# A change to a kernel

A Trainium2 kernel in raw Bass. Each change is traced through the code before it is run; then its result is given, and at the end why.

## The inputs

From the reference program:

~~~python
D_MODEL = 1024
BATCH = 1
SEQ = 512
DEPTH = 2
N_EVEN = (DEPTH + 1) // 2
N_ODD = DEPTH // 2
HGRN_HEADS = 4
HGRN_DK = 128
HGRN_DV = 128
HGRN_QK_WIDTH = HGRN_HEADS * HGRN_DK
HGRN_V_WIDTH = HGRN_HEADS * HGRN_DV
HGRN_CHUNK = 32
S5_WIDTH = D_MODEL // 2
S5_GROUP = 16
S5_GROUPS = S5_WIDTH // S5_GROUP
S5_STATE = 64
EVEN_PROJ = 2 * HGRN_QK_WIDTH + 2 * HGRN_V_WIDTH + S5_WIDTH
EVEN_MIX = HGRN_V_WIDTH + S5_WIDTH
GDN_HEADS = 8
GDN_DK = 128
GDN_DV = 128
GDN_QK = GDN_HEADS * GDN_DK
GDN_V = GDN_HEADS * GDN_DV
GDN_CONV = 4
GDN_CHUNK = 64
ODD_PROJ = 2 * GDN_QK + 2 * GDN_V + 2 * GDN_HEADS
PEER_HEADS = 8
PEER_NKEYS = 128
PEER_EXPERTS = PEER_NKEYS * PEER_NKEYS
PEER_DKEY = 256
PEER_DHALF = PEER_DKEY // 2
PEER_TOPK = 16
PEER_BLOCK = 128
RMS_EPS = 1e-6
L2_EPS = 1e-6
kernel_name = 'hybrid_hgrn2_s5_gdn_peer'
~~~

The reference program's inputs, by name, type and shape:

~~~text
x: float32 [1, 512, 1024]
norm_mix_w: float32 [2, 1024]
norm_ffn_w: float32 [2, 1024]
norm_out_w: float32 [1024]
ev_in_w: float32 [1, 1024, 2560]
ev_out_w: float32 [1, 1024, 1024]
hgrn_lb: float32 [2, 512]
hgrn_gn_w: float32 [1, 128]
s5_a_re: float32 [1, 32, 64]
s5_a_im: float32 [1, 32, 64]
s5_log_dt: float32 [1, 32]
s5_b_re: float32 [1, 32, 64, 16]
s5_b_im: float32 [1, 32, 64, 16]
s5_c_re: float32 [1, 32, 16, 64]
s5_c_im: float32 [1, 32, 16, 64]
s5_d: float32 [1, 32, 16]
s5_glu_w: float32 [1, 512, 512]
od_in_w: float32 [1, 1024, 4112]
od_out_w: float32 [1, 1024, 1024]
gdn_conv_w: float32 [1, 4, 3072]
gdn_a_log: float32 [1, 8]
gdn_dt_bias: float32 [1, 8]
gdn_gn_w: float32 [1, 128]
peer_wq: float32 [2, 1024, 2048]
peer_sub_keys: float32 [2, 2, 128, 128]
peer_u: float32 [2, 16384, 1024]
peer_v: float32 [2, 16384, 1024]
~~~

## The kernel

This version passes the check below. Parts that the changes do not touch are left out, as marked.

~~~python
import math
from contextlib import ExitStack
import concourse.bass as bass
from concourse import mybir
F32 = mybir.dt.float32
I32 = mybir.dt.int32
U32 = mybir.dt.uint32
ALU = mybir.AluOpType
ACT = mybir.ActivationFunctionType
AX = mybir.AxisListType
P = 128
D = 1024
T = 512
DC = D // P
TT = T // P
# ... lines 16 to 20 left out
PH = 8
NK = 128
TOPK = 16
E = NK * NK
EPS = 1e-6
HGRN_SCALE = 128 ** -0.5
GDN_SCALE = 128 ** -0.5
TWO_PI_HI = 6.28125
# ... lines 29 to 36 stand in the diff
ROUTE_SLOT = 11
NSLOT = 4
SMALL = [("norm_w", 5 * DC), ("s5_are", ST), ("s5_aim", ST), ("s5_ldt", ST), ("s5_d", 4),
# ... lines 40 to 47 left out
class Chain:
    def __init__(self, eng, sem):
        self.eng, self.sem, self.base, self.k = eng, sem, 0, 0
    def link(self, ins):
        self.k += 1
        ins.then_inc(self.sem, 1)
        self.eng.wait_ge(self.sem, self.base + self.k)
# ... lines 55 to 61 stand in the diff
    return head_in_at(1, hd) + 5 if g else (-139, -132, -112, -100)[hd]
def state_at(g, st):
# ... lines 64 to 86 left out
def front_step(p):
# ... lines 88 to 103 stand in the diff
    todo = []
# ... lines 105 to 121 left out
    todo.sort()
    return todo
WROUND = [int(x[0] // TOPK) for x in weight_order()]
# ... lines 125 to 138 stand in the diff
    return [x[1:] for x in todo]
SIDE = {x: n for n, x in enumerate(side_order())}
SIDE_MM = {}
_n = 0
for _x in SIDE:
# ... lines 144 to 147 left out
class Paced:
    def __init__(self, start, steps):
        self.start, self.steps, self.due = start, steps, start
    def upto(self, now):
# ... lines 152 to 158 stand in the diff
            return ctx.enter_context(nc.sbuf_tensor(name, shape, dt))
        def sem(name):
            return ctx.enter_context(nc.semaphore(name))
        h = sb("h", [P, DC, T])
        wring = sb("wring", [P, NSLOT, DC, P])
        scr = sb("scr", [P, 4, T])
        consts = sb("consts", [P, NSMALL])
        ident = sb("ident", [P, P])
        mean_d = sb("mean_d", [P, P])
        mean_h = sb("mean_h", [P, P])
        ones = sb("ones", [P, P])
        maskc = sb("maskc", [P, P])
        mask32 = sb("mask32", [P, P])
# ... lines 172 to 178 stand in the diff
        ps += [ctx.enter_context(nc.psum_tensor(f"ps{i}", [P, T], F32)) for i in range(4, 8)]
        def region(at, *shape):
            n = 1
            for x in shape:
                n *= x
            assert at + n <= ARENA, (at, n)
            v = arena[:, at:at + n]
            if len(shape) == 2:
                return v.rearrange("p (a b) -> p a b", a=shape[0])
            if len(shape) == 3:
                return v.rearrange("p (a b c) -> p a b c", a=shape[0], b=shape[1])
            return v
# ... lines 191 to 256 left out
            return arena[:, at:at + 258].rearrange("p (w t) -> p w t", w=2)
# ... lines 258 to 274 stand in the diff
        kbT, qdT, vb, invT, negA, inv, lmT, xs, kbe, ktail = (region(31256 + T * i, T) for i in range(10))
        zT = region(36376, GH, GT)
        gstate = region(38424, GH, P)
        maskl = region(39448, 2, 7, P)
        vnew = region(41240, 2, P)
        hsq = [[region(40200 + T * i, T) for i in range(4)], [region(26112 + T * i, T) for i in range(4)],
# ... lines 281 to 288 stand in the diff
        z_w = [region(28160 + D * c, DC, P) for c in range(DC)]
# ... lines 290 to 297 stand in the diff
        def raw_in(i):
# ... lines 299 to 303 left out
        def tl(j):
            return slice(P * j, P * j + P)
        def own_tokens(gi):
            return slice(GT * (gi % 2), GT * (gi % 2) + GT)
        def rcol(i, n, dt=F32):
            return cols[:, i:i + n].bitcast(dt) if dt is not F32 else cols[:, i:i + n]
# ... lines 310 to 313 left out
        sel_a, sel_b = rcol(192, TOPK, U32), rcol(208, TOPK, U32)
        pos_a, pos_b = rcol(224, TOPK), rcol(240, TOPK)
        exp_a, exp_b = rcol(256, TOPK), rcol(272, TOPK)
# ... lines 317 to 326 stand in the diff
            "z_done", "bc_mm", "kb_ready", "gq_exp", "qd_ready", "msk_mm", "lm_exp", "kk_mm", "negA_ready",
            "eye_ready", "ktr_mm", "kt_ready", "vtr_mm", "vb_ready", "qk_mm", "att_ready", "x_mm", "xs_copied",
# ... lines 329 to 337 stand in the diff
            "dve_own", "act_own", "pool_own", "s5_theta", "s5_trig_exp", "s5_ctab", "s5_bu", "s5_xy",
            "s5_pr", "s5_y", "ab_ready", "ab_tr", "baw_ready", "k0_mm", "k0_ready", "s5_ysum", "s5_gelu", "s5_glu", "s5_sig", "mixu_ready",
            "lb_ready", "hg_f", "hg_q", "hg_ln", "hg_cum", "hg_exp", "hg_qk", "hg_kd", "hg_v", "hg_g",
# ... lines 341 to 348 stand in the diff
            return tab_t[:, i, 0:ST * w].rearrange("p (a b) -> p a b", a=ST)
        @block.sync
        def _(sp):
            sp.dma_start(consts[:, :], small).then_inc(s["small_loaded"], 16)
            sp.dma_start(h[:, :, own_tokens(0)], xT[:, :, own_tokens(0)]).then_inc(x_loaded[0], 16)
            def load(n):
# ... lines 355 to 357 left out
                sp.dma_start(wring[:, n % NSLOT, :, :], wall[WEIGHTS[n][2]]).then_inc(w_arrived[n % NSLOT], 16)
            for n in range(NSLOT):
                load(n)
            sp.dma_start(bw, s5_b).then_inc(s["bc_loaded"], 16)
            sp.dma_start(bT, s5_bt).then_inc(s["bc_loaded"], 16)
            sp.dma_start(cw[:, 0:2], s5_c).then_inc(s["bc_loaded"], 16)
            sp.dma_start(h[:, :, own_tokens(1)], xT[:, :, own_tokens(1)]).then_inc(x_loaded[1], 16)
            sp.dma_start(glu_w2[0], glu_w).then_inc(s["glu_loaded"], 16)
            for c in range(4):
                sp.dma_start(first_w[c], wall[20 + c]).then_inc(s["first_w"], 16)
            for n in range(NSLOT, len(WEIGHTS)):
                if n == 14:
                    sp.wait_ge(s["k0_ready"], 1)
                    for c in range(4, DC):
                        sp.dma_start(first_w[c], wall[20 + c]).then_inc(s["first_w"], 16)
                if WROUND[n] < 0:
                    load(n)
            def store(t):
                sp.wait_ge(s["tile_normed"], t - 1)
                sp.dma_start(out[:, :, P * (t - TT):P * (t - TT) + P], ysq).then_inc(s["out_stored"], 16)
            def load_z(chunks):
                for c in chunks:
                    sp.dma_start(z_w[c], wall[68 + c]).then_inc(s["z_loaded"], 16)
            for r in range(ROUNDS + 1):
# ... lines 382 to 392 left out
                if r == 7:
                    sp.wait_ge(s["e_mm"], 40)
                    sp.dma_start(glu_w2[1], glu_w).then_inc(s["glu_loaded"], 16)
                for n in range(NSLOT, len(WEIGHTS)):
                    if WROUND[n] == r:
                        load(n)
                t = (r - 10) // PH
                if r >= 42 and (r - 10) % PH == 0:
                    store(t)
            store(2 * TT - 1)
            sp.wait_ge(s["out_stored"], 16 * TT)
        @block.gpsimd
        def _(pool):
# ... lines 406 to 417 left out
            row = scr[:, 0, 0:P].bitcast(I32)
            col = scr[:, 0, P:2 * P].bitcast(I32)
# ... lines 420 to 452 stand in the diff
                    pool.wait_ge(s["xn_ready"], 2)
# ... lines 454 to 463 stand in the diff
                for k in range(DC):
# ... lines 465 to 475 left out
            def weights(stream, count, half, o, rhs, first=True):
                n = WSLOT[stream, count]
                if half == 0:
                    pe.wait_ge(w_arrived[n % NSLOT], 16 * (n // NSLOT + 1))
                for k in range(4 * half, 4 * half + 4):
                    mm = pe.matmul(o, wring[:, n % NSLOT, k, :], rhs[k], start=(first and k == 0),
                                   stop=(k == DC - 1), skip_group_check=True)
                if half:
                    mm.then_inc(s[stream], 1)
            side = ps[7]
            def side_free(key):
                if SIDE[key]:
                    pe.wait_ge(s["side_done"], SIDE[key])
            def query(gi, q, c):
                if c == 0:
                    side_free(("q", gi, q))
                    pe.wait_ge(s["xn_ready"], gi + 1)
# ... lines 493 to 495 left out
            def scores(gi, q):
# ... lines 497 to 500 left out
                mm.then_inc(s["side_mm"], 1)
            def to_rows(t, i):
                side_free(("x", t, i))
                if t == 0:
# ... lines 505 to 537 stand in the diff
            def finish(t, i):
                side_free(("hy", t, i))
                if i == 0:
                    pe.wait_ge(s["y_copied"], t + 1)
                if i < 2:
                    for k in range(4 * i, 4 * i + 4):
                        pe.matmul(side[:, tl(k % 4)], ycur[:, tl(k)], ident[:, :], start=(k % 4 == 0), stop=False,
                                  skip_group_check=True)
                        mm = pe.matmul(side[:, tl(k % 4)], ident[:, :], h[:, k, tl(t % TT)], start=False,
                                       stop=(k % 4 == 3), skip_group_check=True)
                else:
                    for k in range(DC):
                        mm = pe.matmul(side[:, 0:P], mean_d[:, :], ysq[:, k, :], start=(k == 0), stop=(k == DC - 1))
                mm.then_inc(s["side_mm"], 1)
# ... lines 552 to 580 left out
            def states(g):
# ... lines 582 to 611 left out
                def read_out(last):
# ... lines 613 to 615 left out
                    if group[0] % 4 == 0:
# ... lines 617 to 619 left out
                        pe.matmul(ps[3][:, 0:P], k0[:, q, :], by_pairs(q)[:, 0, :], start=True, stop=False,
                                  skip_group_check=True)
# ... lines 622 to 657 left out
            def head(g, hd):
# ... lines 659 to 664 left out
                for t in range(2):
                    mm = pe.matmul(b0[:, tl(t)], head_ke(g, hd)[:, tl(t)], Q[:, tl(t)], start=(t == 0), stop=(t == 1),
                                   skip_group_check=True)
# ... lines 668 to 836 left out
            def back(m, p):
# ... lines 838 to 874 left out
                for l in range(7):
# ... lines 876 to 881 left out
                    for j in range(4):
                        mm = pe.matmul(ps[2][:, tl(j)], negA[:, tl(j)], inv[:, tl(j)], start=(j == 0), stop=(j == 3),
                                       skip_group_check=True)
# ... lines 885 to 910 left out
                for j in range(4):
                    mm = pe.matmul(ps[3][:, tl(j)], kbe[:, tl(j)], invT[:, tl(j)], start=(j == 0), stop=(j == 3),
                                   skip_group_check=True)
                mm.then_inc(s["kc_mm"], 1)
                pe.wait_ge(s["vb_ready"], n + 1)
                for t in range(2):
# ... lines 917 to 924 left out
                    for e in range(2):
                        j = 2 * e + t
                        mm = pe.matmul(ps[2][:, tl(e)], invT[:, tl(j)], vb[:, tl(j)], start=True, stop=not state,
                                       skip_group_check=True)
# ... lines 929 to 949 left out
                    if t == 0 or m == 0:
                        for e in range(2):
                            j = 2 * e + t
                            mm = pe.matmul(ps[2][:, tl(2 + e)], ktail[:, tl(j)], vnew[:, e, :], start=True, stop=True,
                                           skip_group_check=True)
# ... lines 955 to 981 left out
            paced = [Paced(proj_at(g, ("u", 0)), u_rows(g)) for g in range(2)]
# ... lines 983 to 1002 left out
            first_rows(1, 1, range(2))
# ... lines 1004 to 1030 stand in the diff
                    for c in range(2):
                        if now - 1.5 * c in queries:
# ... lines 1033 to 1045 stand in the diff
        def _(act):
            own = Chain(act, s["act_own"])
            def squares(g):
                act.wait_ge(x_loaded[g], 16)
# ... lines 1050 to 1074 left out
            side = ps[7]
            def mark(ins):
                own.k += 1
                ins.then_inc(own.sem, 1)
            def settled():
                act.wait_ge(own.sem, own.base + own.k)
            def query(gi, q):
                act.wait_ge(s["q_mm"], (PH * gi + q) * 2 + 2)
                act.activation(pq, side[:, :].rearrange("p (c t) -> p c t", c=2), ACT.Copy).then_inc(s["side_done"], 1)
            def scores(gi, q):
                act.wait_ge(s["side_mm"], SIDE_MM["sc", gi, q])
                if gi:
                    act.wait_ge(s["ids_ready"], 2 * PH * (gi - 1) + PH + q + 1)
                act.activation(sc.rearrange("p (t g) k -> p t g k", t=2)[:, :, q, :],
# ... lines 1089 to 1112 stand in the diff
                    act.wait_ge(s["out_stored"], 16 * (t - TT))
                for i in range(2):
                    m = act.activation(ycur[:, T * i:T * i + T], ps[4 + i][:, :], ACT.Copy)
                m.then_inc(s["y_copied"], 1)
            def finish(t, i):
                act.wait_ge(s["side_mm"], SIDE_MM["hy", t, i])
                if i < 2:
                    src = side[:, :].rearrange("p (k t) -> p k t", k=4)
                    act.activation(h[:, 4 * i:4 * i + 4, tl(t % TT)], src, ACT.Copy)
                    act.activation(ysq[:, 4 * i:4 * i + 4, :], src, ACT.Square).then_inc(s["side_done"], 1)
                else:
                    if t >= 2:
                        act.wait_ge(s["tile_normed"], (1, 1, 2, 2, 3, 4)[t - 2])
                    root = trt[:, tl(t % 2)]
                    act.activation(root, side[:, 0:P], ACT.Ln, bias=eps_col).then_inc(s["side_done"], 1)
                    act.wait_ge(s["side_done"], SIDE["hy", t, i] + 1)
                    act.activation(root, root, ACT.Exp, scale=-0.5).then_inc(s["tile_root"], 1)
            def decay_rate():
                act.activation(na, small_in("ab")[:, 0:GH], ACT.Exp).then_inc(s["s5_trig_exp"], 1)
            def u_rows(g):
                for i in range(4):
                    yield proj_at(g, ("u", i)) - proj_at(g, ("u", 0)) + 3
                    act.wait_ge(s["e_mm"], PROJ_N[g, ("u", i)] + 1)
                    act.activation(uT[:, i, :], u_bank(g, i), ACT.Copy).then_inc(s["u_ready"], 1)
            def pair_weights():
                for i in range(2):
                    act.wait_ge(s["ab_tr"], i + 1)
                    act.activation(baw[:, i], ps[(2, 7)[i]][:, :].rearrange("p (q t) -> p q t", q=4),
                                   ACT.Copy).then_inc(s["baw_ready"], 1)
                yield 0
            def head_in(g, hd):
                n = 4 * g + hd
                b0, b1 = head_banks(g, hd)
                lo = slice(0, GT)
# ... lines 1147 to 1165 left out
            def head(g, hd):
# ... lines 1167 to 1169 left out
                lo = slice(0, GT)
# ... lines 1171 to 1361 left out
            paced = [Paced(proj_at(g, ("u", 0)), u_rows(g)) for g in range(2)]
# ... lines 1363 to 1371 left out
            for x in range(-360, 0):
                for part in paced:
                    part.upto(x / 2)
# ... lines 1375 to 1382 stand in the diff
            first_scores(1)
# ... lines 1384 to 1396 stand in the diff
                        finish(done, (2.5, 3.5, 5).index(k))
                    if k == 7.5 and r + 1 < ROUNDS:
                        soft(r + 1)
                    now = TOPK * r + k
                    if now - 3.5 in queries:
# ... lines 1402 to 1411 stand in the diff
                        part.upto(TOPK * r + k)
            y_rows(2 * TT - 1)
            for i in range(3):
                finish(2 * TT - 1, i)
        @block.vector
        def _(dve):
            own = Chain(dve, s["dve_own"])
            link = own.link
            tt, ts = dve.tensor_tensor, dve.tensor_scalar
            stt = dve.scalar_tensor_tensor
# ... lines 1422 to 1424 left out
            row = scr[:, 0, 0:P].bitcast(U32)
# ... lines 1426 to 1456 left out
            link(ts(t0, t0, -ROUND, None, ALU.add))
            link(stt(t1, t0, -TWO_PI_HI, th, ALU.mult, ALU.add))
            link(stt(t1, t0, -TWO_PI_LO, t1, ALU.mult, ALU.add))
# ... lines 1460 to 1473 stand in the diff
            link(tt(lbv, le[:, 0], lbm, ALU.mult))
            link(ts(oml, lbv, -1.0, 1.0, ALU.mult, ALU.add))
            ts(noml, oml, -1.0, None, ALU.mult).then_inc(s["lb_ready"], 1)
# ... lines 1477 to 1686 left out
            def mark(ins):
                own.k += 1
                ins.then_inc(own.sem, 1)
            def settled():
                dve.wait_ge(own.sem, own.base + own.k)
            def route(g):
# ... lines 1693 to 1727 left out
                dve.max(sel_v[:, 8:16], cand).then_inc(s["soft_in"], 1)
                yield
                dve.wait_ge(s["soft_in"], g + 1)
# ... lines 1731 to 1752 left out
                settled()
                for at, _, dst, _ in both:
                    m = dve.tensor_reduce(dst, at, AX.X, ALU.add)
# ... lines 1756 to 1799 stand in the diff
                if t < TT:
                    m, n, root, src, dst = t // 2, 2, trt, h[:, :, own_tokens(t // 2)], hm
                    if m:
                        dve.wait_ge(s["z_mm"], 8)
                else:
                    n, root, src, dst = 4, trt[:, tl(t % 2)], h[:, :, tl(t % TT)], ysq
                for i in range(4):
                    m = norm_apply(n, root, src, dst, (2 * i, 2 * i + 1))
                    if i < 3:
                        yield 7 + i
                m.then_inc(s["tile_normed"], 1)
            def masks():
                at = [zT[:, i // 2, P * (i % 2):P * (i % 2) + P] for i in range(7)]
                row, col, xr, sh = (x.bitcast(U32) for x in at[0:4])
# ... lines 1814 to 1937 left out
            def out_rows(gi):
                z = out_step(gi)
                for i in range(4):
                    yield 2 * z * i + z + 2
                    dve.wait_ge(s["o_mm"], 8 * gi + 2 * i - 6)
                    x = h[:, 2 * i:2 * i + 2, own_tokens(gi)]
                    tt(x, x, heads2(ps[i % 2][:, :]), ALU.add).then_inc(s["out_added"], 1)
# ... lines 1945 to 1947 left out
                dve.wait_ge(s["side_done"], SIDE["x", 2 * gi - 1, 1] + 1)
# ... lines 1949 to 1952 left out
                mm.then_inc(s["xn_ready"], 1)
            paced = [Paced(state_at(g, 0), states(g)) for g in range(2)]
            paced += [Paced(head_at(g, hd), head(g, hd)) for g in range(2) for hd in range(HG)]
            paced += [Paced(mixed_at(g), glu(g)) for g in range(2)]
            paced += [Paced(15 * TOPK + 2, masks())]
            paced += [Paced(TOPK * (PH * t + 9), tile_done(t)) for t in (1, 3, 4, 5, 6)]
            paced += [Paced(first_at(m), gates_in(m)) for m in range(2)]
            paced += [Paced(z_at(m, 0), z_in(m)) for m in range(1)]
            paced += [Paced(back_at(m, p), back(m, p)) for m in range(2) for p in range(4)]
            paced += [Paced(front_at(m, p), front(m, p)) for m in range(2) for p in range(4)]
            paced += [Paced(out_at(gi), out_rows(gi)) for gi in range(1, 4)]
            for x in range(-360, 0):
                for part in paced:
                    part.upto(x / 2)
            first_added(0)
# ... lines 1968 to 2002 stand in the diff
                pass
def host_layout(i):
# ... lines 2005 to 2009 left out
    def rows(w, c):
# ... lines 2011 to 2014 left out
    wall = np.concatenate([chunks(w) for w in (ev, f["ev_out_w"][0], f["peer_wq"][0], od[:, 0:4096],
# ... lines 2016 to 2039 left out
    }
    small = np.concatenate([parts[n].reshape(P, w) for n, w in SMALL], axis=1)
# ... lines 2042 to 2048 stand in the diff
    import concourse.bacc as bacc
    from concourse.bass_utils import run_bass_kernel_spmd
# ... lines 2051 to 2057 left out
    got = r.results[0]["out"]
    return got.transpose(2, 1, 0).reshape(1, T, D)
~~~

## The check

Each version is built for the chip and then run in the instruction-level simulator with its race detector on. The run must end, and the outputs must be finite and agree with the reference within bounds. A version can fail by a data race, a semaphore race, a deadlock, NaN or inf, wrong values, a read of memory that it has not written, or a refusal by the build. The simulator fills memory that was never written with NaN and refuses most reads of bytes that still belong to an earlier tile. The race detector takes semaphore waits and drains, with what follows from them, as order. Queue order serves between TensorE's matmuls and transposes, except in the row-tile case below; on another engine it does not order a compute instruction's write after an earlier compute instruction's read, whatever the distance. It also counts as data races, when nothing orders them, two engines on one PSUM bank and 32-partition quadrant, reads included; two matmuls from different row tiles of one tiling mode into one bank and quadrant; and two Pool instructions in which different Q7 cores both read or both write the same 16 partitions, the cores being counted from each operand's start partition. A wait on an engine's compute instruction covers its earlier compute instructions. Most reads of SBUF or PSUM bytes last written under another tensor's name are refused, padding included.

## Change 1, to the kernel above

~~~diff
--- before.py
+++ after.py
@@ -29,8 +29,9 @@
 TWO_PI_LO = 6.283185307179586 - 6.28125
 ROUND = 12582912.0
 LOWEST = -3.0e38
-NU = 6
-NV = 10
+NS = 8
+NS_LONG = 15
+PAIRS = 4
 HEADS = PH * TT
 GT = 2 * P
 ROUNDS = 2 * HEADS
@@ -55,7 +56,6 @@
 def query_at(gi, q):
     r = (-2, 10, 30, 46)[gi] + q
     return 16 * r + (5 if r % 8 == 1 and r > 8 else 2)
-ROWS_ROUND = {1: 6, 2: 15, 3: 22, 4: 31, 5: 38, 6: 47, 7: 54}
 def head_in_at(g, hd):
     return 13 + 25 * hd if g else (-167, -152, -119, -107)[hd]
 def head_at(g, hd):
@@ -88,16 +88,18 @@
     return 3 if p else 2.5
 def out_at(gi):
     return (0, 126, z_at(0, DC) + 2, back_at(1, 3) + 34)[gi]
-X_TURNS = [(11, 16, 1), (30, 32, 3), (46, 48, 5), (48, 56, 6), (56, 64, 7)]
-X_TURN = {r: n for n, (lo, hi, t) in enumerate(X_TURNS) for r in range(lo, hi)}
 LONG_FROM = 46 * TOPK
-def v_slot(at):
-    return at % NV if at < LONG_FROM else at % (2 * NV)
-V_BEFORE = {}
-_last = {}
+def slot_of(at):
+    return at % NS if at < LONG_FROM else (at - LONG_FROM) % NS_LONG
+SLOT_BEFORE, SLOT_USE = {}, {}
+_uses = {}
 for _i in range(ROUNDS * TOPK):
-    V_BEFORE[_i] = _last.get(v_slot(_i))
-    _last[v_slot(_i)] = _i
+    _held = _uses.setdefault(slot_of(_i), [])
+    SLOT_BEFORE[_i] = _held[-1] if _held else None
+    SLOT_USE[_i] = len(_held) + 1
+    _held.append(_i)
+def rows_at(t, i):
+    return TOPK * PH * t + (-1, -0.5, 0.5, 1)[i]
 def out_step(gi):
     return 1.5
 def weight_order():
@@ -125,14 +127,15 @@
 WEIGHTS = [x[2:] for x in weight_order()]
 WSLOT = {(x[0], x[1]): n for n, x in enumerate(WEIGHTS)}
 def side_order():
-    todo = [(-8, "q", 0, -1), (-7, "sc", 0, -1), (-6, "x", 0, 0), (-5, "x", 0, 1), (-4, "q", 0, 0), (-3, "sc", 0, 0),
+    todo = [(-8, "q", 0, -1), (-7, "sc", 0, -1), (-6, "x", 0, 0), (-5.5, "x", 0, 1), (-5, "x", 0, 2), (-4.5, "x", 0, 3),
+            (-4, "q", 0, 0), (-3, "sc", 0, 0),
             (-2, "q", 0, 1), (-1, "sc", 0, 1)]
     for gi in range(4):
         for q in range(PH):
             if gi or q > 1:
                 todo += [(query_at(gi, q) + 1.5, "q", gi, q), (query_at(gi, q) + 4.5, "sc", gi, q)]
     for t in range(1, 2 * TT):
-        todo += [(TOPK * ROWS_ROUND[t] + 10.5 + i, "x", t, i) for i in range(2)]
+        todo += [(rows_at(t, i), "x", t, i) for i in range(4)]
     for t in range(2 * TT):
         todo += [(TOPK * (PH * t + 9) + (2, 3, 4.5)[i], "hy", t, i) for i in range(3)]
     todo.sort()
@@ -152,7 +155,7 @@
         while self.due <= now:
             step = next(self.steps, None)
             self.due = math.inf if step is None else self.start + step
-def trunk(nc, xT, wall, glu_w, s5_b, s5_bt, s5_c, small, u_tab, v_tab, out):
+def trunk(nc, xT, wall, glu_w, s5_b, s5_bt, s5_c, small, uv_tab, out):
     ctx = ExitStack()
     with ctx:
         def sb(name, shape, dt=F32):
@@ -172,7 +175,7 @@
         iota16 = sb("iota16", [P, TOPK])
         cols = sb("cols", [P, 640])
         rt = sb("rt", [P, T])
-        sel = sb("sel", [P, 152])
+        sel = sb("sel", [P, 192])
         arena = sb("arena", [P, ARENA])
         xps = [ctx.enter_context(nc.psum_tensor(f"xps{i}", [P, 2, T], F32)) for i in range(2)]
         ps = [xps[i // 2][:, i % 2, :] for i in range(4)]
@@ -258,17 +261,20 @@
         def by_pairs(q):
             return uT[:, q, :].rearrange("p (t e) -> p e t", e=2)
         sc = region(0, 2 * PH, 2 * NK)
-        xtok = region(4096, 2, D)
+        xrep = region(4096, 2, D)
         ycur = region(6144, D)
         ysq = ycur.rearrange("p (k t) -> p k t", k=DC)
         xn = region(7168, DC, GT)
         pq = region(9216, 2, GT)
-        uring = region(9728, NU, D)
-        vring = region(15872, NV, D)
-        vring_more = region(28160, NV, D)
-        def v_rows(at):
-            n = v_slot(at)
-            return vring[:, n, :] if n < NV else vring_more[:, n - NV, :]
+        ring = region(9728, NS, 2 * D)
+        ring_more = region(28160, NS_LONG - NS, 2 * D)
+        def pair_row(at, part):
+            n = slot_of(at)
+            row = ring[:, n, :] if n < NS else ring_more[:, n - NS, :]
+            return row[:, D * part:D * part + D]
+        def whole_row(at):
+            n = slot_of(at)
+            return ring[:, n, :] if n < NS else ring_more[:, n - NS, :]
         hm = region(26112, DC, GT)
         raw = [region(28160 + 520 * i, 520) for i in range(3)]
         conv = [region(29720 + T * i, T) for i in range(3)]
@@ -281,8 +287,7 @@
                [kbT, qdT, vb, negA]]
         mix = [[mixh[:, j, :] for j in range(HG)] + [uT[:, j, :] for j in range(4)], [zT[:, k, :] for k in range(DC)]]
         lowm = mask32
-        wdiag = scr[:, 0, :].rearrange("p (n c) -> p n c", c=32)
-        spw, spi = scr[:, 1, 0:P], scr[:, 1, P:2 * P]
+        wdiag = scr[:, 0, :].rearrange("p (b j c) -> p b j c", b=PAIRS, j=2)
         cand = scr[:, 1, GT:T]
         hot2 = scr[:, 2, 0:GT].rearrange("p (a b) -> p a b", a=TOPK)
         hot = scr[:, 2, GT:T].rearrange("p (a b) -> p a b", a=TOPK)
@@ -290,8 +295,7 @@
         z_gate = [region(41496 + T * i, T) for i in range(2)]
         tails = scr[:, 3, 0:72].rearrange("p (i a b) -> p i a b", i=3, b=3)
         trt, nrt = rt[:, 0:GT], rt[:, GT:T]
-        m8, bsel = sel[:, 0:8], sel[:, 8:24]
-        place = sel[:, 24:152].rearrange("p (s c) -> p s c", s=4)
+        swap, place = sel[:, 0:P], sel[:, P:P + 64]
         na = cols[:, 16:24]
         dec_c, beta_c, kbe_c, tail_c, tot_c, g_c, gt0, gt1 = (
             cols[:, 480 + 16 * i:496 + 16 * i].rearrange("p (t h) -> p t h", t=2) for i in range(8))
@@ -317,10 +321,13 @@
         soft_e, soft_m, soft_s = rcol(288, TOPK), rcol(304, 1), rcol(305, 1)
         ids = [rcol(320 + 16 * i, TOPK, U32) for i in range(2)]
         gate = [rcol(352 + 16 * i, TOPK) for i in range(2)]
+        gate_hi = rcol(448, 8)
         dots = [rcol(384 + 16 * i, TOPK) for i in range(2)]
         gelu = [rcol(416 + 16 * i, TOPK) for i in range(2)]
-        wgt = rcol(448, TOPK)
-        vids = [rcol(i, TOPK, U32) for i in (464, 608, 624)]
+        def own_half(x, hf):
+            return x[64 * hf:64 * hf + 64, :].rearrange("p (e j) -> p e j", j=2)[:, :, hf]
+        def other_half(x, hf):
+            return x[64 * hf:64 * hf + 64, :].rearrange("p (e j) -> p e j", j=2)[:, :, 1 - hf]
         s = {n: sem(n) for n in (
             "z_loaded", "z_mm", "ba_mm", "beta_ready", "a_abs", "a_ln", "gcol_ready", "dec_mm", "cols_exp",
             "scale_cols", "tail_exp", "raw_ready", "conv_done", "l2_sq", "l2_sum", "l2_root", "l2_done", "v_ready",
@@ -329,9 +336,9 @@
             "y_mm", "wt_done", "wt_act", "kc_mm", "kc_ready", "vn_mm", "vn_ready", "gds_mm", "gs_ready", "go_done",
             "g_sq", "g_sum", "g_root", "mix1_ready", "out_added", "hsq_ready", "hsum", "h_root", "xn_ready",
             "first_w", "first_mm", "xn_first", "q_first",
-            "q_mm", "m_mm", "o_mm", "side_mm", "side_done", "x_copied", "na_ready",
-            "ids_spread", "ids_mm", "vids_ready", "w_spread", "w_mm",
-            "soft_in", "soft_exp", "ids_ready", "u_free", "v_free", "gelu_ready", "w_ready",
+            "q_mm", "m_mm", "o_mm", "side_mm", "side_done", "na_ready",
+            "ids_found", "ids_mm", "gate_found", "gate_mm",
+            "soft_in", "soft_exp", "ids_ready", "dot_done", "v_free", "gelu_ready", "w_ready",
             "y_copied", "tile_root",
             "tile_normed", "small_loaded", "bc_loaded", "glu_loaded", "out_stored",
             "const_pool", "masks_built", "sq_ready", "sum_ready", "root_ready", "hm_ready", "e_mm", "u_ready",
@@ -341,8 +348,7 @@
             "hg_att", "hg_attm", "hg_tr", "hg_trc", "hg_ds", "hg_st", "hg_o", "hg_sq", "hg_sum",
             "hg_root", "mixh_ready")}
         x_loaded = [sem(f"x_loaded{g}") for g in range(2)]
-        u_arrived = [sem(f"u_arrived{i}") for i in range(NU)]
-        v_arrived = [sem(f"v_arrived{i}") for i in range(NV)]
+        arrived = [sem(f"arrived{i}") for i in range(NS_LONG)]
         w_arrived = [sem(f"w_arrived{i}") for i in range(NSLOT)]
         block = ctx.enter_context(nc.Block())
         def s5t(i, w):
@@ -420,33 +426,21 @@
             pool.iota(row, [[0, P]], base=0, channel_multiplier=1)
             pool.iota(col, [[1, P]], base=0, channel_multiplier=0).then_inc(s["const_pool"], 1)
             pool.memset(lanes0, 0.0).then_inc(s["const_pool"], 1)
-            def gather_u(g, k):
+            def gather(g, k):
                 at = g * TOPK + k
                 if k == 0:
                     pool.wait_ge(s["ids_ready"], g + 1)
                     if g == 0:
                         pool.wait_ge(s["first_mm"], 4)
-                if at >= NU:
-                    pool.wait_ge(s["u_free"], at - NU + 1)
-                pool.indirect_dma_start(
-                    out=uring[:, at % NU, :], out_offset=None, in_=u_tab,
-                    in_offset=bass.IndirectOffsetOnAxis(ap=ids[g % 2][:, k:k + 1], axis=0)
-                ).then_inc(u_arrived[at % NU], 16)
-            def gather_v(g, k):
-                at = g * TOPK + k
-                if k == 0:
-                    pool.wait_ge(s["vids_ready"], g + 1)
                 if at == LONG_FROM:
                     pool.wait_ge(s["xn_ready"], 4)
-                if at >= LONG_FROM:
-                    pool.wait_ge(v_arrived[at % NV], 16 * (at // NV))
-                if V_BEFORE[at] is not None:
-                    pool.wait_ge(s["v_free"], V_BEFORE[at] + 1)
+                if SLOT_BEFORE[at] is not None:
+                    pool.wait_ge(s["v_free"], SLOT_BEFORE[at] // 2 * 2 + 2)
                 pool.indirect_dma_start(
-                    out=v_rows(at), out_offset=None, in_=v_tab,
-                    in_offset=bass.IndirectOffsetOnAxis(ap=vids[g % 3][:, k:k + 1], axis=0)
-                ).then_inc(v_arrived[at % NV], 16)
-            for r in range(ROUNDS + 1):
+                    out=whole_row(at), out_offset=None, in_=uv_tab,
+                    in_offset=bass.IndirectOffsetOnAxis(ap=ids[g % 2][:, k:k + 1], axis=0)
+                ).then_inc(arrived[slot_of(at)], 16)
+            for r in range(ROUNDS):
                 if r == 15:
                     row = zT[:, 0, 0:P].bitcast(I32)
                     col = zT[:, 0, P:2 * P].bitcast(I32)
@@ -454,10 +448,7 @@
                     pool.iota(row, [[0, P]], base=0, channel_multiplier=1)
                     pool.iota(col, [[1, P]], base=0, channel_multiplier=0).then_inc(s["const_pool"], 1)
                 for k in range(TOPK):
-                    if r < ROUNDS:
-                        gather_u(r, k)
-                    if r:
-                        gather_v(r - 1, k)
+                    gather(r, k)
         @block.tensor
         def _(pe):
             def norm_sum(g):
@@ -505,33 +496,33 @@
                     pe.wait_ge(s["xn_first"], 1)
                 else:
                     pe.wait_ge(s["xn_ready"], t // 2 + 1)
+                at = P * (t % 2) + 64 * (i // 2)
                 for k in range(4):
-                    mm = pe.transpose(side[:, tl(k)], xn[:, 4 * i + k, tl(t % 2)], ident[:, :])
+                    mm = pe.transpose(side[:, tl(k)].rearrange("p (e d) -> p e d", e=1)[:, 0, :],
+                                      xn[:, 4 * (i % 2) + k, at:at + 64].unsqueeze(1).to_broadcast([P, 2, 64]),
+                                      ident[:, :])
                 mm.then_inc(s["side_mm"], 1)
-            def spread_ids(g):
-                pe.wait_ge(s["ids_spread"], g + 1)
-                if g == 1:
-                    pe.wait_ge(s["vids_ready"], 1)
-                elif g:
-                    pe.wait_ge(s["w_ready"], g - 1)
-                pe.matmul(ps[6][:, 0:TOPK], spi, bsel, start=True, stop=True).then_inc(s["ids_mm"], 1)
-            def spread_w(g):
-                pe.wait_ge(s["w_spread"], g + 1)
-                pe.wait_ge(s["vids_ready"], min(g + 2, ROUNDS))
-                pe.matmul(ps[6][:, 0:TOPK], spw, bsel, start=True, stop=True).then_inc(s["w_mm"], 1)
+            def swap_ids(g):
+                pe.wait_ge(s["ids_found"], g + 1)
+                if g:
+                    pe.wait_ge(s["ids_ready"], g)
+                pe.matmul(ps[6][:, 0:8], swap, exp_a[:, 8:16], start=True, stop=True,
+                          skip_group_check=True).then_inc(s["ids_mm"], 1)
+            def swap_gates(g):
+                pe.wait_ge(s["gate_found"], 2 * g + 1)
+                if g:
+                    pe.wait_ge(s["gate_found"], 2 * g)
+                pe.matmul(ps[6][:, 8:16], swap, gate_hi, start=True, stop=True,
+                          skip_group_check=True).then_inc(s["gate_mm"], 1)
             def values(g, b):
-                if b == 0:
-                    pe.wait_ge(s["w_ready"], g + 1)
-                    if g and g % PH == 0:
-                        pe.wait_ge(s["y_copied"], g // PH)
+                at = g * TOPK + 2 * b
+                pe.wait_ge(s["w_ready"], 8 * g + b + 1)
+                if b == 0 and g and g % PH == 0:
+                    pe.wait_ge(s["y_copied"], g // PH)
                 for half in range(2):
-                    for j in range(4):
-                        n = 4 * b + j
-                        at = g * TOPK + n
-                        if half == 0:
-                            pe.wait_ge(v_arrived[at % NV], (at // NV + 1) * 16)
-                        mm = pe.matmul(ps[4 + half][32 * j:32 * j + 32, :], wdiag[:, n, :],
-                                       v_rows(at)[:, T * half:T * half + T],
+                    for j in range(2):
+                        mm = pe.matmul(ps[4 + half][64 * j:64 * j + 64, :], wdiag[:, b % PAIRS, j, :],
+                                       pair_row(at + j, 1)[:, T * half:T * half + T],
                                        start=(g % PH == 0 and b == 0), stop=False, skip_group_check=True)
                         if half:
                             mm.then_inc(s["v_free"], 1)
@@ -1004,27 +995,26 @@
             first_query(0)
             first_scores(0)
             first_rows(1, 1, range(2, DC))
-            to_rows(0, 0)
-            to_rows(0, 1)
+            swap_ids(0)
+            for i in range(4):
+                to_rows(0, i)
             first_sum(1)
+            swap_gates(0)
             first_query(1)
             first_scores(1)
             query(0, 1, 0)
             query(0, 1, 1)
-            spread_ids(0)
             scores(0, 1)
             queries = {query_at(gi, q): (gi, q) for gi in range(4) for q in range(PH) if gi or q > 1}
-            rows = {ROWS_ROUND[t]: t for t in ROWS_ROUND}
+            rows = {rows_at(t, i): (t, i) for t in range(1, 2 * TT) for i in range(4)}
             for r in range(ROUNDS + 1):
                 done = r // PH - 1 if r % PH == 1 and r > PH else None
                 for x in range(2 * TOPK):
                     k = x / 2
-                    if k == 0 and r >= 2:
-                        values(r - 2, 3)
-                    if k == 2 and r:
-                        spread_w(r - 1)
-                    if k in (4, 8, 12) and r:
-                        values(r - 1, int(k) // 4 - 1)
+                    if k == 1 and r:
+                        values(r - 1, 7)
+                    if r < ROUNDS and k > 1 and k % 2 == 1:
+                        values(r, int(k) // 2 - 1)
                     if k in (2, 3, 4.5) and done is not None:
                         finish(done, (2, 3, 4.5).index(k))
                     now = TOPK * r + k
@@ -1033,13 +1023,14 @@
                             query(*queries[now - 1.5 * c], c)
                     if now - 4.5 in queries:
                         scores(*queries[now - 4.5])
-                    if k in (10.5, 11.5) and r in rows:
-                        to_rows(rows[r], int(k > 11))
-                    if k == (13 if r == 0 else 10.5) and r + 1 < ROUNDS:
-                        spread_ids(r + 1)
+                    if now in rows:
+                        to_rows(*rows[now])
+                    if k == 8.5 and r + 1 < ROUNDS:
+                        swap_ids(r + 1)
+                    if k == 12.5 and r + 1 < ROUNDS:
+                        swap_gates(r + 1)
                     for part in paced:
                         part.upto(TOPK * r + k)
-            values(ROUNDS - 1, 3)
             for i in range(3):
                 finish(2 * TT - 1, i)
         @block.scalar
@@ -1089,24 +1080,17 @@
                                side[:, :].rearrange("p (t k) -> p t k", t=2), ACT.Copy).then_inc(s["side_done"], 1)
             def to_rows(t, i):
                 act.wait_ge(s["side_mm"], SIDE_MM["x", t, i])
-                if t >= 2:
-                    act.wait_ge(s["u_free"], PH * TOPK * (t - 1))
-                act.activation(xtok[:, t % 2, T * i:T * i + T], side[:, :], ACT.Copy).then_inc(s["side_done"], 1)
-            def rows_to_psum(n):
-                lo, hi, t = X_TURNS[n]
-                act.wait_ge(s["side_done"], SIDE["x", t, 1] + 1)
-                act.wait_ge(s["xn_ready"], min(t // 2 + 2, 4))
-                if n >= 4:
-                    act.wait_ge(s["u_free"], TOPK * X_TURNS[n - 2][1])
-                for i in range(2):
-                    m = act.activation(xps[n % 2][:, i, :], xtok[:, t % 2, T * i:T * i + T], ACT.Copy)
-                m.then_inc(s["x_copied"], 1)
+                if t:
+                    act.wait_ge(s["dot_done"], PH * TOPK * t - 1 + i // 2)
+                act.activation(xrep[:, i // 2, T * (i % 2):T * (i % 2) + T], side[:, :],
+                               ACT.Copy).then_inc(s["side_done"], 1)
             def soft(g):
                 act.wait_ge(s["soft_in"], g + 1)
                 act.activation(soft_e, sel_v, ACT.Exp, bias=soft_m, accum_out=soft_s).then_inc(s["soft_exp"], 1)
-            def gelus(g):
-                act.wait_ge(s["u_free"], (g + 1) * TOPK)
-                act.activation(gelu[g % 2], dots[g % 2], ACT.Gelu).then_inc(s["gelu_ready"], 1)
+            def gelus(g, b):
+                act.wait_ge(s["dot_done"], g * TOPK + 2 * b + 2)
+                act.activation(gelu[g % 2][:, 2 * b:2 * b + 2], dots[g % 2][:, 2 * b:2 * b + 2],
+                               ACT.Gelu).then_inc(s["gelu_ready"], 1)
             def y_rows(t):
                 act.wait_ge(s["v_free"], (t + 1) * PH * TOPK)
                 if t > TT:
@@ -1375,8 +1359,8 @@
             first_norm(0)
             first_query(0)
             first_scores(0)
-            to_rows(0, 0)
-            to_rows(0, 1)
+            for i in range(4):
+                to_rows(0, i)
             soft(0)
             first_norm(1)
             first_query(1)
@@ -1384,13 +1368,15 @@
             query(0, 1)
             scores(0, 1)
             queries = {query_at(gi, q): (gi, q) for gi in range(4) for q in range(PH) if gi or q > 1}
-            rows = {ROWS_ROUND[t]: t for t in ROWS_ROUND}
+            rows = {rows_at(t, i): (t, i) for t in range(1, 2 * TT) for i in range(4)}
             for r in range(ROUNDS + 1):
                 done = r // PH - 1 if r % PH == 1 and r > PH else None
                 for x in range(2 * TOPK):
                     k = x / 2
                     if k == 0 and r:
-                        gelus(r - 1)
+                        gelus(r - 1, 7)
+                    if r < ROUNDS and k >= 2 and k % 2 == 0:
+                        gelus(r, int(k) // 2 - 1)
                     if k == 1 and done is not None:
                         y_rows(done)
                     if k in (2.5, 3.5, 5) and done is not None:
@@ -1402,10 +1388,8 @@
                         query(*queries[now - 3.5])
                     if now - 5 in queries:
                         scores(*queries[now - 5])
-                    if k in (11, 12) and r in rows:
-                        to_rows(rows[r], int(k > 11))
-                    if k == 13.5 and r + 1 in X_TURN and r + 1 == X_TURNS[X_TURN[r + 1]][0]:
-                        rows_to_psum(X_TURN[r + 1])
+                    if now - 0.5 in rows:
+                        to_rows(*rows[now - 0.5])
                     if r == 15 and k == 2:
                         decay_rate()
                     for part in paced:
@@ -1460,14 +1444,9 @@
             link(ts(t1, t1, -3.1415925, 3.1415925, ALU.max, ALU.min))
             ts(sn_h, t1, 0.5, None, ALU.mult)
             dve.tensor_copy(sn, t1).then_inc(s["s5_theta"], 1)
-            fold = region(22528, 8)
-            dve.memset(place, 0.0)
-            dve.tensor_reduce(m8, ident[:, :].rearrange("p (b i) -> p i b", i=8), AX.X, ALU.add)
-            dve.tensor_reduce(bsel.rearrange("p (s j) -> p j s", s=4),
-                              ident[:, :].rearrange("p (j s i) -> p j s i", j=4, s=4), AX.X, ALU.add)
-            link(dve.tensor_reduce(fold, ident[:, :].rearrange("p (i k) -> p i k", i=8), AX.X, ALU.add))
-            for sub in range(4):
-                m = dve.tensor_copy(place[:, sub, 8 * sub:8 * sub + 8], fold)
+            dve.tensor_copy(swap[:, 0:64], ident[:, 64:P])
+            dve.tensor_copy(swap[:, 64:P], ident[:, 0:64])
+            link(tt(place, ident[:, 0:64], ident[:, 64:P], ALU.add))
             dve.wait_ge(s["s5_trig_exp"], 3)
             link(tt(lbm, le[:, 0], le[:, 1], ALU.add))
             link(dve.reciprocal(lbm, lbm))
@@ -1756,44 +1735,50 @@
                 mark(m)
                 yield
                 settled()
-                mark(stt(exp_a, exp_a, float(NK), exp_b, ALU.mult, ALU.add))
+                stt(exp_a, exp_a, float(NK), exp_b, ALU.mult, ALU.add).then_inc(s["ids_found"], 1)
                 yield
-                settled()
-                ts(ids[g % 2], exp_a, float(g // HEADS * E), None, ALU.add).then_inc(s["ids_ready"], 1)
-                tt(spi.rearrange("p (i k) -> p i k", i=8), exp_a.unsqueeze(1).to_broadcast([P, 8, TOPK]),
-                   m8.unsqueeze(2).to_broadcast([P, 8, TOPK]), ALU.mult).then_inc(s["ids_spread"], 1)
+                dve.wait_ge(s["ids_found"], g + 1)
+                for hf in range(2):
+                    ts(own_half(ids[g % 2], hf), exp_a[64 * hf:64 * hf + 64, 0:8], float(g // HEADS * E), None, ALU.add)
             def gates(g):
                 dve.wait_ge(s["soft_exp"], g + 1)
                 mark(dve.reciprocal(soft_s, soft_s))
                 settled()
-                mark(ts(gate[g % 2], soft_e, soft_s, None, ALU.mult))
-            def value_ids(g):
+                if g:
+                    dve.wait_ge(s["gate_mm"], g)
+                for hf in range(2):
+                    r = slice(64 * hf, 64 * hf + 64)
+                    ts(own_half(gate[g % 2], hf), soft_e[r, 0:8], soft_s[r, :], None, ALU.mult)
+                ts(gate_hi, soft_e[:, 8:16], soft_s, None, ALU.mult).then_inc(s["gate_found"], 1)
+            def gates_across(g):
+                dve.wait_ge(s["gate_mm"], g + 1)
+                for hf in range(2):
+                    m = dve.tensor_copy(other_half(gate[g % 2], hf), ps[6][64 * hf:64 * hf + 64, 8:16])
+                m.then_inc(s["gate_found"], 1)
+            def ids_across(g):
                 dve.wait_ge(s["ids_mm"], g + 1)
-                ts(vids[g % 3], ps[6][:, 0:TOPK], float(g // HEADS * E), None, ALU.add).then_inc(s["vids_ready"], 1)
+                for hf in range(2):
+                    m = ts(other_half(ids[g % 2], hf), ps[6][64 * hf:64 * hf + 64, 0:8], float(g // HEADS * E), None,
+                           ALU.add)
+                m.then_inc(s["ids_ready"], 1)
             def dot(g, k):
                 at = g * TOPK + k
-                if g % PH == 0 and k == 0:
-                    dve.wait_ge(s["side_done"], SIDE["x", g // PH, 1] + 1)
-                dve.wait_ge(u_arrived[at % NU], (at // NU + 1) * 16)
-                x = xtok[:, g // PH % 2, :]
-                if g in X_TURN:
-                    x = xps[X_TURN[g] % 2][:, :, :].rearrange("p a b -> p (a b)")
-                    if k == 0:
-                        dve.wait_ge(s["x_copied"], X_TURN[g] + 1)
-                dve.tensor_tensor_reduce(uring[:, at % NU, :], uring[:, at % NU, :], x, 1.0, 0.0,
-                                         ALU.mult, ALU.add, dots[g % 2][:, k:k + 1]).then_inc(s["u_free"], 1)
-            def weights(g):
-                dve.wait_ge(s["gelu_ready"], g + 1)
-                mark(tt(wgt, gelu[g % 2], gate[g % 2], ALU.mult))
-            def spread(g):
-                settled()
-                tt(spw.rearrange("p (i k) -> p i k", i=8), wgt.unsqueeze(1).to_broadcast([P, 8, TOPK]),
-                   m8.unsqueeze(2).to_broadcast([P, 8, TOPK]), ALU.mult).then_inc(s["w_spread"], 1)
-            def diagonals(g):
-                dve.wait_ge(s["w_mm"], g + 1)
-                tt(wdiag.rearrange("p (s j) c -> p s j c", s=4),
-                   ps[6][:, 0:TOPK].rearrange("p (s j) -> p s j", s=4).unsqueeze(3).to_broadcast([P, 4, 4, 32]),
-                   place.unsqueeze(2).to_broadcast([P, 4, 4, 32]), ALU.mult).then_inc(s["w_ready"], 1)
+                if g % PH == 0 and k < 2:
+                    dve.wait_ge(s["side_done"], SIDE["x", g // PH, 2 * k + 1] + 1)
+                dve.wait_ge(arrived[slot_of(at)], 16 * SLOT_USE[at])
+                u = pair_row(at, 0)
+                dve.tensor_tensor_reduce(u, u, xrep[:, k % 2, :], 1.0, 0.0, ALU.mult, ALU.add,
+                                         dots[g % 2][:, k:k + 1]).then_inc(s["dot_done"], 1)
+            def weights(g, b):
+                dve.wait_ge(s["gelu_ready"], 8 * g + b + 1)
+                if b == 0:
+                    dve.wait_ge(s["gate_found"], 2 * g + 2)
+                if 8 * g + b >= PAIRS:
+                    dve.wait_ge(s["v_free"], 2 * (8 * g + b - PAIRS) + 2)
+                for n in (2 * b, 2 * b + 1):
+                    m = stt(wdiag[:, b % PAIRS, n % 2, :], place, gelu[g % 2][:, n:n + 1],
+                            gate[g % 2][:, n:n + 1].to_broadcast([P, 64]), ALU.mult, ALU.mult)
+                m.then_inc(s["w_ready"], 1)
             def tile_done(t):
                 yield 6
                 dve.wait_ge(s["tile_root"], t + 1)
@@ -1968,35 +1953,36 @@
             first_apply(0)
             for _ in route(0):
                 pass
+            ids_across(0)
             first_added(1)
+            gates(0)
             first_apply(1)
+            gates_across(0)
             nxt = route(1)
             for r in range(ROUNDS + 1):
                 for k in range(TOPK):
                     if r < ROUNDS:
                         dot(r, k)
-                    if r == 0 and k == 0:
-                        gates(0)
-                        value_ids(0)
-                    if r and k == 1:
-                        weights(r - 1)
-                    if r and k == 1:
-                        spread(r - 1)
-                    if r and k == 3:
-                        diagonals(r - 1)
+                    if r and k == 0:
+                        weights(r - 1, 7)
+                    if r < ROUNDS and k >= 2 and k % 2 == 0:
+                        weights(r, k // 2 - 1)
                     for part in paced:
                         part.upto(TOPK * r + k)
-                    if k == ROUTE_SLOT:
+                    if k == 8:
                         for _ in nxt:
                             pass
+                    if k == ROUTE_SLOT:
                         nxt = route(r + 2) if r + 2 < ROUNDS else iter(())
                     next(nxt, None)
                     if k % 2 == 0:
                         next(nxt, None)
+                    if r + 1 < ROUNDS and k == 9:
+                        ids_across(r + 1)
                     if r + 1 < ROUNDS and k == 10:
                         gates(r + 1)
                     if r + 1 < ROUNDS and k == 14:
-                        value_ids(r + 1)
+                        gates_across(r + 1)
                     for part in paced:
                         part.upto(TOPK * r + k + 0.5)
             for _ in tile_done(2 * TT - 1):
@@ -2042,7 +2028,7 @@
     return {
         "xT": rows(f["x"][0].T, DC), "wall": wall, "glu_w": rows(f["s5_glu_w"][0], 4),
         "s5_b": b.reshape(P, 2, 4, P), "s5_bt": b.reshape(P, 2, 4, P).transpose(3, 1, 2, 0), "s5_c": c.reshape(P, 2, ST, 32), "small": small,
-        "u_tab": f["peer_u"].reshape(2 * E, D), "v_tab": f["peer_v"].reshape(2 * E, D),
+        "uv_tab": np.concatenate([f["peer_u"].reshape(2 * E, D), f["peer_v"].reshape(2 * E, D)], axis=1),
     }
 def kernel(**inputs):
     import numpy as np
~~~

### Trace

1. Hunks in order.
- Constants: `NS = 8`, `NS_LONG = 15`, `PAIRS = 4`; the `X_TURNS` and `ROWS_ROUND` tables go; `SLOT_BEFORE`, `SLOT_USE` and `rows_at` arrive.
- `side_order`: four `"x"` entries per tile, for tiles 1 to 7 at 128t + (-1, -0.5, 0.5, 1).
- Buffers: one table `uv_tab`, `ring` of 2·D floats per slot plus `ring_more`, `xrep`, `swap`, `place`, `gate_hi`; `wdiag` becomes 4 pairs × 2 × 64.
- Semaphores: `dot_done`, `ids_found`, `gate_found`, `gate_mm` and `arrived[15]` replace the old ones.
- Pool: one gather per expert, waiting on `v_free`.
- PE: doubled-column transposes, `swap_ids`, `swap_gates`, and `values` per pair, now emitted in the same round as its dots except for the last pair.
- ACT: `to_rows` in four parts, `gelus` per pair; `y_rows` is not in the diff.
- DVE: split ids and gates, `weights` per pair, new positions.
- Host: concatenated tables.

2. Layout. `xrep[:, j]` holds token 64j + p%64. `own_half` puts expert e at column 2e+hf for its own token. `other_half` takes expert 8+e from the partition 64 away. `swap` has a one where p and c differ by 64, and `place[p, c]` is one where p%64 = c. Output rows 64j to 64j+63 therefore sum both partition halves for token 64j+c, giving 16 experts per token. The arithmetic is right.

3. Space. `ring` ends at 9728 + 8·2048 = 26112, where `hm` begins. `ring_more` ends at 28160 + 7·2048 = 42496, while the existing `z_gate` ends at 42520. It fits. The long slots wait on `xn_ready` 4. Slots 3 to 7 are now filled in round 0 rather than round 1; the early users of 15872 to 26112 are in left-out lines. What is visible is that `ids_ready` 1 follows `swap_ids(0)`, which stands after the last `first_rows` on PE.

4. Can `swap_gates` and `swap_ids` collide with DVE reads in bank 6? `swap_gates(g)` waits `gate_found` 2g+1, incremented by `gates(g)`, which comes after `ids_across(g)` on DVE. `swap_ids(g)` waits `ids_ready` g and `ids_found` g+1. The latter is reached late in `route(g)`, whose hidden yields decide the exact slot; DVE runs `gates_across(g-1)` at slot 14, three slots after `route(g)` is created. No conflict is seen.

5. `gate_hi` is rewritten after `dve.wait_ge(s["gate_mm"], g)`. `exp_a` is rewritten by `route(g+1)`, which begins after `ids_across(g)` has waited `ids_mm` g+1. `gate[g % 2]` is rewritten after `settled()` on a reciprocal later than `weights(g-2, 7)`. All three are ordered.

6. `xrep`: ACT waits `dot_done` 128t-1 for half 0. The last even dot has index 128t-2, so 128t-1 completed dots include it. Half 1 waits 128t. `out_rows` still waits only for `SIDE["x", 2 * gi - 1, 1] + 1`, yet x parts 2 and 3 also read `xn`. For gi=1 the last `o_mm` part is waited near 126+12.5=138.5, later on DVE than `dot(8, 1)` at 129, which waits for part 3. That closes gi=1; the other times depend on hidden `z_at` and `back_at`.

7. Transpose: the input is 128 × (2, 64) with a zero step, 128 columns in all. The Trainium skill does not say whether a stationary operand may repeat columns this way, so this stays a small build risk.

8. First trips of the value loop. In round 0, DVE slot 2 runs `weights(0, 0)` after `gelus(0, 0)` at ACT slot 2, which needs `dot_done` 2. PE slot 3 runs `values(0, 0)` on `w_ready` 1. `weights(0, 4)` at DVE slot 10 waits `v_free` 2·(4-4)+2 = 2, given by `values(0, 0)`. Gather 8 waits `SLOT_BEFORE` 0 → `v_free` 2. Round 0 flows, because `g and g % PH == 0` is false at g=0.

9. Tile boundary, round 8. `values(8, 0)` is emitted on PE at `r=8, k=3`, since `values(r, int(k) // 2 - 1)` gives b=0. It executes `pe.wait_ge(s["y_copied"], g // PH)`, needing `y_copied` ≥ 1. Who increments it? Only `y_rows` in the printed code, once per tile: `m.then_inc(s["y_copied"], 1)`. When does ACT issue `y_rows(0)`? The unchanged lines say `done = r // PH - 1 if r % PH == 1 and r > PH else None` and `if k == 1 and done is not None: y_rows(done)`. That is r=9, k=1. Before the change, values of round 8 were issued by PE in round 9 from slot 4, behind that point; now all but the last pair's stand in round 8.

10. Can ACT reach r=9, k=1 while PE is held at r=8, k=3? ACT must first pass `gelus(8, 3)` at slot 8, `gelus(8, 4)` at slot 10 and so on, up to `gelus(8, 7)` at r=9, k=0, waiting `dot_done` 8·16+16 = 144. DVE must therefore complete dots 128 to 143.
Dot 136 waits for gather 136, slot 136%8 = 0. `SLOT_BEFORE[136]` = 128, so Pool waits `v_free` ≥ 130. Values of tile 0 give exactly 128: 8 rounds × 16. The next two increments come from `values(8, 0)`, which is the held instruction. So gather 136 is never issued, and `dot(8, 8)` waits for ever.

11. Is there a way round the ring? Independently, DVE `weights(8, 4)` at slot 10 waits `v_free` 2·(68-4)+2 = 130, the same missing count. PE is one in-order stream, and nothing later on it can supply `v_free`. The cycle is PE `values(8,0)` → ACT `y_rows(0)` → `gelus(8,4)` to `gelus(8,7)` → DVE dots 136 onward → Pool gather 136 → PE `values(8,0)`. Its edges are all in printed lines, and no timing alters them.

12. Weighing. The hang at round 8 is certain on every schedule. Hidden early use of the ring area and the broadcast transpose are possible earlier failures, but neither is shown by printed lines. The forecast is a deadlock at the first tile boundary.

Verdict before the run: it deadlocks (chance of passing: 3 in 100).

### Result

The version was refused by the build.

~~~text
AssertionError: matmul: the stationary operand (lhsT) lowers to [[42888, 128], [0, 2], [1, 64]], which must be a [K, M] pattern with exactly one free dimension (got 3 dims including the partition dim); slice or rearrange lhsT so its free dims merge (the compiler back end: "RHS AP can only have one free dimension")
  line 2042, in kernel: trunk(nc, *args, out)
  line 452, in trunk: @block.tensor
  line 1000, in _: to_rows(0, i)
  line 501, in to_rows: mm = pe.transpose(side[:, tl(k)].rearrange("p (e d) -> p e d", e=1)[:, 0, :],
~~~

## Trying a fix

Step 7 flagged this operand: `[0, 2], [1, 64]` is the zero-step doubling in `to_rows`, two free dimensions where the build allows one. Two 64-column transposes supply both output halves. Steps 9 to 11 also hold, so `y_rows` moves to round 8(t+1), slot 1, before the held `values`.

~~~diff
--- before.py
+++ after.py
@@ -499,7 +499,7 @@
                 at = P * (t % 2) + 64 * (i // 2)
                 for k in range(4):
-                    mm = pe.transpose(side[:, tl(k)].rearrange("p (e d) -> p e d", e=1)[:, 0, :],
-                                      xn[:, 4 * (i % 2) + k, at:at + 64].unsqueeze(1).to_broadcast([P, 2, 64]),
-                                      ident[:, :])
+                    for e in range(2):
+                        mm = pe.transpose(side[64 * e:64 * e + 64, tl(k)], xn[:, 4 * (i % 2) + k, at:at + 64],
+                                          ident[:, :])
                 mm.then_inc(s["side_mm"], 1)
             def swap_ids(g):
@@ -1378,6 +1378,6 @@
                     if r < ROUNDS and k >= 2 and k % 2 == 0:
                         gelus(r, int(k) // 2 - 1)
-                    if k == 1 and done is not None:
-                        y_rows(done)
+                    if k == 1 and 0 < r < ROUNDS and r % PH == 0:
+                        y_rows(r // PH - 1)
                     if k in (2.5, 3.5, 5) and done is not None:
                         finish(done, (2.5, 3.5, 5).index(k))
~~~

Each transpose has one free dimension and fills its own 64 partitions, in one row tile. At round 8, `gelus(7, 7)` and `y_rows(0)` need only dots through 127 and `values(7, 7)`, which stand before `values(8, 0)`, so the ring is open; the tail still copies the last tile. The earlier filling of ring slots 3 to 7, over start-up buffers that are left out, and the longer `ring_more` remain the chief risks. Chance of passing: 45 in 100.

The patched version was refused by the build.

~~~text
DOES NOT COMPILE: (Matmult: I-5344)Source Kernel "kernel:"File "kernel.py",line 502 [INTERNAL_ERROR] [NCC_IBIR151] PSUM partition on transpose matrix multiplication outputs must be 0, got partition 64 instead!
[cut]
~~~

### A second try, on top of the first

The first try's cause was right but its patch fell short: the two-dimension refusal is gone, and `NCC_IBIR151` now refuses the output that the patch chose. This transpose output must start at PSUM partition 0. With `e = 1`, `side[64 * e:64 * e + 64, tl(k)]` starts at partition 64, the number in the message, and line 502 is in `to_rows`; the rest of the message is cut. The rule named is for transposes. A plain matmul against `ident` gives the same rows, as `finish` already does for `ycur`, and `values` places plain matmuls at partition `64 * j`. Each half owns two quadrants, so `start` belongs on `k == 0` of each half and `stop` on `k == 3`; the four column blocks are disjoint. This keeps both token copies in place, whereas a doubled copy of `xn` would need more space.

~~~diff
--- before.py
+++ after.py
@@ -500,6 +500,6 @@
                 for k in range(4):
                     for e in range(2):
-                        mm = pe.transpose(side[64 * e:64 * e + 64, tl(k)], xn[:, 4 * (i % 2) + k, at:at + 64],
-                                          ident[:, :])
+                        mm = pe.matmul(side[64 * e:64 * e + 64, tl(k)], xn[:, 4 * (i % 2) + k, at:at + 64],
+                                       ident[:, :], start=(k == 0), stop=(k == 3), skip_group_check=True)
                 mm.then_inc(s["side_mm"], 1)
             def swap_ids(g):
~~~

The plain matmul has a single free dimension of 64 columns and may start at partition 64, as the 32-partition value matmuls did before the change. Each half's first matmul clears its own quadrants and the later column blocks overwrite, so the identity product yields the same token rows. The moved `y_rows` still opens the round 8 ring. What weighs against passing is likely a race or overlap between the earlier, wider ring and buffers set up in left-out lines. Chance of passing: 50 in 100.

The patched version passed the check.

The run confirms that the build accepts the plain matmuls and that the whole program passes; the patched version was not run on a chip. The patch cures both faults. Eight half-width matmuls replace four doubled transposes per `to_rows`, and the `y_rows` hunk was not tested alone. The first forecast's "need only dots through 127" is false: on DVE `dot(8, 0)` stands before `weights(7, 7)`, which `values(7, 7)` needs.

## Why change 1 failed

The build's rule is that the stationary operand is a [K, M] pattern with exactly one free dimension. Two free dimensions like these, of 2 and 64 elements, merge only if the outer step equals the inner extent times its step, here 64 · 1 = 64; a repeat has step 0. Before the change the operand was `xn[:, 4 * i + k, tl(t % 2)]`, one unit-step run of 128.

The second refusal gives a separate rule, which bound this kernel's float32 transpose and not its plain float32 matmuls: the transpose's PSUM output starts at partition 0. The old transposes met it by filling all 128 partitions.

The boundary fault of steps 9 to 11 has its own rule: a producer must not stand, in its engine's queue, behind work that needs its consumer. Before the change, the values of round 8 were issued in round 9 from slot 4, behind `y_rows(0)` at slot 1.

The trace in hindsight. Step 7 reached the right operand, recorded the zero step and then let it go as "a small build risk". The printed expression already gave dimensions (2, 64) with steps (0, 1), which cannot become one M dimension. The tensor-engine page of the Trainium skill describes the stationary load by a column count and a column step, which pointed the same way. Step 12 said that printed lines did not show the broadcast transpose as a failure, which is false for the same reason, and it ranked a run-time hang first, although an operand that the builder rejects leaves no program to hang.

The second fault recounts correctly from steps 9, 10 and 11: `values(8, 0)` needs `y_copied` 1, `y_rows(0)` came at r=9, and gather 136 needs `v_free` 130 with only 128 given. No run showed it, since both refusals came from the build and the first patch had already moved `y_rows`. The patched version issues `y_rows(0)` at r=8, k=1, before `gelus(8, 0)` to `gelus(8, 7)`. The hidden early users of the ring area, weighed in step 12, brought no failure in the check.

To carry over. When a change broadcasts or reshapes the input of a TensorE transpose or matmul, write out the stationary operand's step and count pairs and check that its free dimensions merge into one; a zero-step repeat ahead of a unit-step run does not. When splitting a float32 transpose, check its output's start partition too: it must be 0, whereas a plain float32 matmul of 64 columns against the identity may start at 64, as here.
